# A change to a kernel

A Trainium2 kernel in raw Bass. Each change is traced through the code before it is run; then its result is given, and at the end why.

## The inputs

From the reference program:

~~~python
D_MODEL = 1024
BATCH = 1
SEQ = 512
DEPTH = 2
CHUNK = 64
N_A_LAYERS = max(1, DEPTH // 2)
N_B_LAYERS = DEPTH - N_A_LAYERS
A_HEADS = 16
A_HEAD_DIM = D_MODEL // A_HEADS
A_LEFT_CHUNKS = 8
A_BAND = (A_LEFT_CHUNKS + 1) * CHUNK
A_MAX_REL = 2 * CHUNK
B_HEADS = 16
B_NOPE_DIM = 64
B_ROPE_DIM = 32
B_V_DIM = 64
B_Q_LORA = 384
B_KV_LORA = 256
ROPE_THETA = 10000.0
Q_BLOCK = 128
FFN_DIM = 2816
CONV_WIDTH = 3
NORM_EPS = 1e-6
NEG_INF = -1e30
DEPTH_2 = 1
EPS = 1e-6
DA_HEADS = 8
DA_HEAD_DIM = 64
DA_WIDTH = DA_HEADS * 2 * DA_HEAD_DIM
ML_HEADS = 4
ML_WIDTH = D_MODEL
ML_HEAD_DIM = ML_WIDTH // ML_HEADS
CONV_WIDTH_2 = 4
D_FF = 2816
FFN_RES = 0.5
N_MOD = 9
_drawn_inputs = setup_inputs
def setup_inputs(seed=0):
    out = dict(first_inputs(seed))
    for name, value in second_inputs(seed + 1).items():
        if name != "x":
            out[name + "_2"] = value
    return out
def setup_inputs(seed=0):
    import zlib
    import numpy as np
    out = dict(_drawn_inputs(seed))
    spreads = {}
    factors = {'norm1_g': 8.0,
     'norm2_g': 5.805,
     'kv_mod_b': 8.0,
     'kv_norm_g': 8.0,
     'b_kv_lat_norm_g': 8.0,
     'b_q_norm_g': 8.0,
     'f_conv_b': 6.303,
     'final_g': 2.865,
     'lambda_q1_2': 45.939,
     'lambda_k1_2': 64.0,
     'lambda_q2_2': 14.592,
     'g_subln_2': 50.846,
     'conv_b_2': 8.0,
     'ml_skip_2': 95.714,
     'g_mlnorm_2': 79.021,
     'g_ff2_2': 11.09,
     'g_ff1_2': 5.992}
    for name, (base, spread) in spreads.items():
        noise = np.random.default_rng([zlib.crc32(name.encode()), seed]).standard_normal(out[name].shape)
        drawn = base * np.exp(spread * noise) if base else spread * noise
        out[name] = __import__('jax').numpy.asarray(drawn.astype(out[name].dtype))
    for name, factor in factors.items():
        out[name] = (out[name] * factor).astype(out[name].dtype)
    return out
~~~

## The kernel

This version passes the check below. Parts that the changes do not touch are left out, as marked.

~~~python
from contextlib import ExitStack
import numpy as np
import concourse.bass as bass
from concourse import mybir
F32 = mybir.dt.float32
F32R = mybir.dt.float32r
I32 = mybir.dt.int32
ALU = mybir.AluOpType
ACT = mybir.ActivationFunctionType
AX = mybir.AxisListType
P = 128
D = 1024
DT = D // P
S = 512
ST = S // P
# ... lines 16 to 20 left out
HEADS_A, HD_A = 16, 64
# ... lines 22 to 24 left out
ROPE = 32
ML_HEADS, ML_D = 4, 256
DA_HEADS = 8
# ... lines 28 to 55 left out
def some(value):
    return not isinstance(value, int) or value > 0
class Engine:
# ... lines 59 to 62 left out
    def seen(self, sem):
        return self.n.get(sem.name, 0)
    def next(self, sem, k=1):
        self.n[sem.name] = self.seen(sem) + k
        return self.n[sem.name]
    def up(self, sem):
        self.next(sem)
        return 1
    def tile(self):
        self.ring ^= 1
        return 1 - self.ring
    def skip_tile(self, acc_full):
        self.next(acc_full[self.tile()])
    def repeat(self, count, body, once=(), last_apart=False):
        before = dict(self.n)
        body(0)
        start = dict(self.n)
        fixed = [sem.name for sem in once]
        per = {k: 0 if k in fixed else v - before.get(k, 0) for k, v in start.items()}
        end = count - 1 if last_apart else count
        with self.e.Fori(1, end) as i:
            for k, p in per.items():
                if p:
                    self.n[k] = i * p + before.get(k, 0)
            body(i)
        for k, p in per.items():
            self.n[k] = start[k] + (end - 1) * p
        if last_apart:
            body(count - 1)
# ... lines 92 to 97 left out
def _program(nc, ctx, wstream, mstream, vecs, consts, posn, relrev, wif, x_in, out):
    scratch = nc.dram_tensor("bias_scratch", [HEADS_A, 5 * P], F32, kind="Internal").ap()
    def sem(name):
        return ctx.enter_context(nc.semaphore(name))
# ... lines 102 to 104 left out
    s.const_in = sem("const_in")
# ... lines 106 to 125 left out
    s.rms_ready = sem("rms_ready")
    s.norm_t = sem("norm_t")
    s.x_hi_ready = sem("x_hi_ready")
    s.x_ready = sem("x_ready")
    s.silu_ready = sem("silu_ready")
    s.hid_made = sem("hid_made")
    s.hid_hi_ready = sem("hid_hi_ready")
# ... lines 133 to 138 stand in the diff
    s.pt_full = sem("pt_full")
    s.pt_ready = sem("pt_ready")
    s.o_full = sem("o_full")
    s.o_copied = sem("o_copied")
    s.o_ready = sem("o_ready")
    s.small_ready = sem("small_ready")
    s.angle_ready = sem("angle_ready")
    s.table_ready = sem("table_ready")
    s.rope_out = sem("rope_out")
# ... lines 148 to 176 left out
    s.act_order = sem("act_order")
    s.dve_order = sem("dve_order")
# ... lines 179 to 184 left out
    s.acc_full = pair("acc_full")
    s.acc_taken = pair("acc_taken")
# ... lines 187 to 193 left out
    XH = sb("x_hi", [P, DT, S], F32R)
    XL = sb("x_lo", [P, DT, S], F32R)
# ... lines 196 to 200 left out
    CON = sb("con", [P, NCONST])
# ... lines 202 to 204 left out
    SM = sb("small", [P, 41])
    RS = sb("rms", [P, S])
    RINV = sb("rms_inv", [P, S])
    SQ = sb("squares", [P, 2, S])
    TN = sb("normed", [P, 2, S])
# ... lines 210 to 214 left out
    REV = SQ[0:HEADS_A, :, :].rearrange("p a n -> p (a n)")[:, 0:5 * P]
    _, SLANT = overlay(("pad_s", [P, 32, S], F32), ("slanted", [P, HEADS_A, S], F32))
# ... lines 217 to 227 left out
    _, KC1, QC1, VB1 = overlay(("pad_b", [P, 44, S], F32), ("k_cat1", [P, 2, S], F32), ("q_cat1", [P, 2, S], F32),
                               ("v_b1", [P, S], F32))
    QC, KC, VB = (QC0, QC1), (KC0, KC1), (VB0, VB1)
    QM, KM, VM, XC, XMH, XML, XCH, XCL, WIF = overlay(
        ("q_m", [P, 8, S], F32), ("k_m", [P, 8, S], F32), ("v_m", [P, 8, S], F32), ("x_conv", [P, 8, S], F32),
        ("xm_hi", [P, 2, S], F32R), ("xm_lo", [P, 2, S], F32R), ("xc_hi", [P, 2, S], F32R), ("xc_lo", [P, 2, S], F32R),
        ("w_if", [P, 24, 36], F32))
    _, MB, EM, KST, VST, VTOK, PM, WB, MBD = overlay(
        ("pad_m3", [P, 32, S], F32), ("max_bcast", [P, ML_HEADS, S], F32), ("floor_bcast", [P, ML_HEADS, S], F32),
        ("k_stage", [P, 2, S], F32), ("v_stage", [P, 2, S], F32), ("v_tok", [P, ST, ML_D], F32),
        ("p_m", [P, 2, S], F32), ("w_m", [P, 2, S], F32), ("max_diag", [P, 2, P], F32))
# ... lines 239 to 246 stand in the diff
    STATS = BANK[7]
    def vec(name, j=0, n=1):
        return VEC[:, bass.ds(VEC_AT[name] + j, n)]
    def con(name, rows=P, at=0, n=P):
        a = CONST_AT[name] + at
        return CON[0:rows, a:a + n]
    def f32(ap):
        return ap.bitcast(F32)
    ident, ones = con("ident"), con("ones")
    EPSC, LAM_E, NLAM, SUBG, RSUM, NMAX, NMS, RECP, FAC, SPARE, GCOL = 1, 2, 4, 5, 6, 10, 14, 18, 22, 23, 24
# ... lines 257 to 267 left out
    SCALE_A, SCALE_B, SCALE_D = HD_A ** -0.5, (64 + ROPE) ** -0.5, 64 ** -0.5
    block = ctx.enter_context(nc.Block())
    @block.sync
    def _(eng):
        sp = Engine(eng)
        eng.dma_start(VEC[:], vecs).then_inc(s.const_in, 16)
        eng.dma_start(CON[:], consts).then_inc(s.const_in, 16)
# ... lines 275 to 286 left out
    def _(eng):
# ... lines 288 to 304 left out
    def _(eng):
# ... lines 306 to 308 left out
        def unit():
            slot = slot_of[0]
            slot_of[0] ^= 1
            eng.wait_ge(s.w_split[slot], pe.next(s.w_split[slot]))
            to_release[0] = 1 - slot
            return slot
# ... lines 315 to 323 left out
        def acc_tile():
            b = pe.ring
            pe.ring ^= 1
            if some(pe.seen(s.acc_full[b])):
                eng.wait_ge(s.acc_taken[b], pe.seen(s.acc_full[b]))
            return b
        def full(b, last):
            last.then_inc(s.acc_full[b], pe.up(s.acc_full[b]))
            return s.acc_taken[b], pe.seen(s.acc_full[b])
        def project(slot, xh, xl, nk=8, first=0, wait=None):
            b = acc_tile()
            for k in range(nk):
                if wait:
                    eng.wait_ge(wait, pe.next(wait))
                last = product(BANK[b][:], slot, first + k, xh[:, k, :], xl[:, k, :], k == 0, k == nk - 1)
            return full(b, last)
        def project_steps(slot, xh, xl, nk=8, first=0):
            b = acc_tile()
            for k in range(nk):
                last = product(BANK[b][:], slot, first + k, xh[:, k, :], xl[:, k, :], k == 0, k == nk - 1)
                if k == nk - 1:
                    full(b, last)
                yield
        def token_steps(slot, xh, xl, nk=8, first=0, rest=4):
            b = acc_tile()
            for t in range(ST):
                tok = slice(t * P, (t + 1) * P)
                for k in range(nk):
                    w = slice((first + k) * P, (first + k + 1) * P)
                    release(eng.matmul(BANK[b][:, tok], xh[:, k, tok], WHI[:, slot, w], start=k == 0, stop=False))
                    eng.matmul(BANK[b][:, tok], xl[:, k, tok], WHI[:, slot, w], start=False, stop=False)
                    last = eng.matmul(BANK[b][:, tok], xh[:, k, tok], WLO[:, slot, w], start=False, stop=k == nk - 1)
                    if t == ST - 1 and k == nk - 1:
                        full(b, last)
                    if k % rest == rest - 1:
                        yield
        def advance(steps, n):
            for _ in range(n):
                next(steps, None)
        def ring_taken():
            for b in range(2):
                eng.wait_ge(s.acc_taken[b], pe.seen(s.acc_full[b]))
        def stats(n, count):
            eng.wait_ge(s.sq_ready, pe.next(s.sq_ready))
            eng.matmul(STATS[:], ones, SQ[:, n % 2, :], start=n == 0, stop=n == count - 1).then_inc(s.sq_summed, pe.up(s.sq_summed))
        def ffn():
            def up(i):
                for u in range(4):
                    project(unit(), XH, XL, wait=s.x_ready if u == 0 and isinstance(i, int) else None)
# ... lines 373 to 387 left out
        def out_projection(oh, ol):
# ... lines 389 to 392 left out
            stats(DT - 1, DT)
        def score_ahead(score, b):
            score(b).then_inc(s.sc_full, pe.up(s.sc_full))
        def attention(g, scores, v, probs, turned, ahead, per):
            score, score_next = scores
            def turn(b):
                eng.wait_ge(s.p_ready, pe.next(s.p_ready))
                for c in range(b % 4 + 1):
                    keys = slice(c * P, (c + 1) * P)
                    last = eng.transpose(BANK[5][:, keys], probs[:, b % 2, keys], ident)
                last.then_inc(s.pt_full, pe.up(s.pt_full))
            def values(b):
                e, t = divmod(b, 4)
                eng.wait_ge(s.pt_ready, pe.next(s.pt_ready))
                for c in range(t + 1):
                    last = eng.matmul(BANK[6 + g][64 * e:64 * e + 64, t * P:(t + 1) * P],
                                      v[:, c * P + 64 * e:c * P + 64 * e + 64], turned[:, b % 2, c * P:(c + 1) * P],
                                      start=c == 0, stop=c == t)
                if b == 7:
                    last.then_inc(s.o_full, pe.up(s.o_full))
            if some(pe.seen(s.o_out[g])):
                eng.wait_ge(s.o_out[g], pe.seen(s.o_out[g]))
            pe.next(s.o_out[g])
            for b in range(8):
                advance(ahead, per[b])
                if b:
                    values(b - 1)
                turn(b)
                if b + 3 < 8:
                    score_ahead(score, b + 3)
            if score_next:
                ring_taken()
                for b in range(3):
                    score_ahead(score_next, b)
# ... lines 427 to 433 stand in the diff
        for hd in range(HEADS_A):
            if some(hd - 1):
                eng.wait_ge(s.table_taken, hd - 1)
            eng.matmul(BANK[4 + hd % 2][:], con("flip"), SLANT[:, hd, :], start=True, stop=True).then_inc(s.table_full, pe.up(s.table_full))
        def mod_vector(i):
            if some(pe.seen(s.mod_done)):
                eng.wait_ge(s.mod_done, pe.seen(s.mod_done))
            pe.next(s.mod_done)
            for half in range(2):
                eng.wait_ge(s.macc_ready[half], pe.next(s.macc_ready[half]))
                for n in range(4):
                    last = eng.matmul(BANK[2][:, 4 * half + n:4 * half + n + 1], TN[:, half, n * P:(n + 1) * P], ones[:, 0:1],
                                      start=True, stop=True)
                last.then_inc(s.mod_summed, pe.up(s.mod_summed))
        pe.repeat(M_ADA, mod_vector)
        pe.repeat(NMOD - M_ADA, mod_vector)
        eng.wait_ge(s.mod_done, NMOD)
        eng.wait_ge(s.small_ready, pe.next(s.small_ready))
        eng.matmul(BANK[2][:, 0:2], ones, SM[:, LAM_E:LAM_E + 2], start=True, stop=True).then_inc(s.small_full, pe.up(s.small_full))
        for n in range(DT):
            stats(n, DT)
        def heads_ahead():
            yield from project_steps(unit(), XH, XL)
            yield from project_steps(unit(), XH, XL)
            yield from token_steps(unit(), XH, XL)
        project(unit(), XH, XL, wait=s.x_ready)
        project(unit(), XH, XL)
        advance(token_steps(unit(), XH, XL), 8)
        def score_a(g):
            def score(b):
                e, t = divmod(b, 4)
                rows = slice(64 * e, 64 * e + 64)
                return eng.matmul(BANK[2 + b % 3][:, 0:(t + 1) * P], QA[rows, g, t * P:(t + 1) * P],
                                  KA[rows, g, 0:(t + 1) * P], start=True, stop=True)
# ... lines 468 to 476 left out
        pe.repeat(4, group_a, last_apart=True)
# ... lines 478 to 481 left out
        for u in range(3):
            k_rope = project(unit(), XH, XL, wait=s.x_ready if u == 0 else None)
        for u in range(3):
            project(unit(), XH, XL, wait=s.x_ready if u == 0 else None)
# ... lines 486 to 517 left out
        pe.repeat(4, group_b, last_apart=True)
# ... lines 519 to 536 left out
        pe.repeat(ML_HEADS, head_in, once=(s.x_ready,))
        for b in range(2):
            eng.wait_ge(s.acc_taken[b], pe.seen(s.acc_full[b]))
# ... lines 540 to 550 left out
        for hd in range(ML_HEADS):
            for r, row in enumerate((YN[0:4, 1, :], TN[0:4, 0, :])):
# ... lines 553 to 555 left out
                eng.matmul(BANK[4 + m % 2][:], con("sel", 4, hd * P), row, start=True, stop=True).then_inc(s.bcast_full, pe.up(s.bcast_full))
        def head_cell(i):
            for u in range(2):
                project(unit(), XH, XL)
            eng.wait_ge(s.stage_in, pe.next(s.stage_in, 4))
            for d in range(2):
                for t in range(ST):
                    last = eng.transpose(BANK[5 + d][:, t * P:(t + 1) * P], VST[:, d, t * P:(t + 1) * P], ident)
            last.then_inc(s.vt_full, pe.up(s.vt_full))
            def score(t):
# ... lines 566 to 568 left out
                last.then_inc(s.sc_full, pe.up(s.sc_full))
# ... lines 570 to 572 left out
            for t in range(ST):
                eng.wait_ge(s.pm_ready, pe.next(s.pm_ready))
                keys = PM[:, t % 2, 0:S - t * P]
                eng.matmul(BANK[4][:, t * P:S], ones, keys, start=t == 0, stop=t == ST - 1)
                for n in range(2):
                    last = eng.matmul(BANK[5 + n][:, t * P:S], VTOK[:, t, n * P:(n + 1) * P], keys,
                                      start=t == 0, stop=t == ST - 1)
                last.then_inc(s.num_full, pe.up(s.num_full))
                if t + 2 < ST:
                    score(t + 2)
            for n in range(2):
                stats(n, 2)
        pe.repeat(ML_HEADS, head_cell)
        def merge_b(i):
            for u in range(2):
                project(unit(), XH, XL)
                project(unit(), YH, YL)
# ... lines 590 to 607 stand in the diff
                        last = eng.transpose(BANK[6][:, c * P:(c + 1) * P], AD[:, t % 2, c * P:(c + 1) * P], ident)
                    last.then_inc(s.pt_full, pe.up(s.pt_full))
# ... lines 610 to 628 stand in the diff
                project(unit(), OHC, OLC)
        eng.wait_ge(s.o_ready, pe.next(s.o_ready, DA_HEADS))
        pe.repeat(DT // 2, merge_a)
        eng.wait_ge(s.y_ready, pe.next(s.y_ready, DT))
        out_projection(MH, ML)
        ffn()
    @block.scalar
    def _(eng):
        act = Engine(eng)
        copy = lambda out, in_, **k: eng.activation(out, in_, ACT.Copy, **k)
        eng.dma_start(REV[:, 383:640], relrev).then_inc(s.rev_in, 16)
        eng.wait_ge(s.const_in, 32)
# ... lines 641 to 644 left out
        eng.dma_start(SLANT[:], bass.AP(scratch.tensor, 0, [[1, P], [5 * P, HEADS_A], [1, S]])).then_inc(s.bias_in, 16)
        def mod_load(i):
            for half in range(2):
                if some(act.seen(s.macc_ready[half])):
# ... lines 649 to 651 left out
        act.repeat(NMOD, mod_load)
        eng.wait_ge(s.small_full, act.next(s.small_full))
        eng.activation(SM[:, LAM_E:LAM_E + 2], BANK[2][:, 0:2], ACT.Exp).then_inc(s.lam_exp, act.up(s.lam_exp))
        def square(src, n, mark=None):
            if some(act.seen(s.sq_ready) - 1):
                eng.wait_ge(s.sq_summed, act.seen(s.sq_ready) - 1)
            if mark:
                eng.wait_ge(*mark)
            eng.activation(SQ[:, n % 2, :], src, ACT.Square).then_inc(s.sq_ready, act.up(s.sq_ready))
        def root(width):
            eng.wait_ge(s.sq_summed, act.seen(s.sq_ready))
            eng.activation(RS[:], STATS[:], ACT.Sqrt, scale=1.0 / width, bias=SM[:, EPSC:EPSC + 1]).then_inc(s.rms_ready, act.up(s.rms_ready))
# ... lines 664 to 668 left out
        def modulate(norm):
            shift = mod(NORMS[norm][1])
            for n in range(DT):
                eng.wait_ge(s.norm_t, act.next(s.norm_t))
                eng.activation(YN[:, n % 2, :], TN[:, n % 2, :], ACT.Identity, bias=shift[:, n:n + 1]).then_inc(s.act_order, act.up(s.act_order))
                eng.activation(XH[:, n, :], TN[:, n % 2, :], ACT.Identity, bias=shift[:, n:n + 1]).then_inc(s.x_hi_ready, act.up(s.x_hi_ready))
        def ffn(conv):
            def up(i):
                for u in range(2):
                    b = act.tile()
                    c = act.next(s.acc_full[b])
                    if not conv:
                        eng.wait_ge(s.acc_full[b], c)
                    if conv:
                        eng.wait_ge(s.acc_taken[b], c)
                        eng.activation(SG[:], YG[:], ACT.Silu).then_inc(s.silu_ready, act.up(s.silu_ready))
                    else:
                        eng.activation(SG[:], BANK[b][:], ACT.Silu).then_inc(s.acc_taken[b], 1)
                    b = act.tile()
                    c = act.next(s.acc_full[b])
                    if conv:
                        eng.wait_ge(s.const_in, 32)
                        eng.wait_ge(s.hid_made, act.next(s.hid_made))
                    else:
                        eng.wait_ge(s.const_in, 32)
                        eng.wait_ge(s.acc_taken[b], c)
                    copy(HH[:, 2 * i + u, :], MM[:]).then_inc(s.hid_hi_ready, act.up(s.hid_hi_ready))
# ... lines 696 to 705 left out
        def attention(g, exp, o_hi_last, turned, ahead):
            def turn(b):
                eng.wait_ge(s.pt_full, act.next(s.pt_full))
                copy(turned[:, b % 2, 0:(b % 4 + 1) * P], BANK[5][:, 0:(b % 4 + 1) * P]).then_inc(s.pt_ready, act.up(s.pt_ready))
# ... lines 710 to 726 left out
        def take(dst):
            b = act.tile()
            eng.wait_ge(s.acc_full[b], act.next(s.acc_full[b]))
            copy(dst, BANK[b][:]).then_inc(s.acc_taken[b], 1)
        for dst in (QA, KA, VA):
            take(dst[:, 0, :])
        def group_a(i):
            for g in range(2):
                last = g == 1 and isinstance(i, int) and i == 3
                ahead = {} if last else {1: lambda: take(QA[:, 1 - g, :]), 4: lambda: take(KA[:, 1 - g, :]),
                                         6: lambda: take(VA[:, 1 - g, :])}
                def exp(b):
                    w = (b % 4 + 1) * P
                    return eng.activation(PA[:, b % 2, 0:w], SA[:, b % 2, 0:w], ACT.Exp, bias=SM[:, NMAX + b % 4:NMAX + b % 4 + 1],
                                          accum_out=SM[:, RSUM + b % 4:RSUM + b % 4 + 1])
                first = g == 0 and isinstance(i, int) and i == 0
                attention(g, exp, None if first else OH[:, 2 * i + g - 1, :], PTA, ahead)
        act.repeat(4, group_a, last_apart=True)
# ... lines 745 to 751 left out
        for dst in (CR[:, 0, :], CR[:, 1, :], KRR[:]):
# ... lines 753 to 756 left out
        for dst in (PB[:, 0, :], PB[:, 1, :], PTB[:, 0, :]):
# ... lines 758 to 761 left out
        for j, dst in enumerate((SINM, COSM)):
# ... lines 763 to 802 left out
        def group_b(i):
            for g in range(2):
                last = g == 1 and isinstance(i, int) and i == 3
                ahead = {} if last else {0: lambda: take_queries(1 - g, i + g), 2: lambda: take_heads(KC[1 - g]),
                                         6: lambda: take(VB[1 - g][:])}
                def exp(b):
                    w = (b % 4 + 1) * P
                    return eng.activation(PB[:, b % 2, 0:w], BANK[2 + b % 3][:, 0:w], ACT.Exp, scale=SCALE_B,
                                          bias=SM[:, NMS + b % 4:NMS + b % 4 + 1],
                                          accum_out=SM[:, RSUM + b % 4:RSUM + b % 4 + 1])
                first = g == 0 and isinstance(i, int) and i == 0
                attention(g, exp, None if first else OHB[:, 2 * i + g - 1, :], PTB, ahead)
        act.repeat(4, group_b, last_apart=True)
# ... lines 816 to 826 left out
        def head_in(i):
# ... lines 828 to 836 left out
            for dst in (VM, QM, KM):
                for n in range(2):
# ... lines 839 to 841 left out
                    copy(dst[:, 2 * i + n, :], BANK[b][:]).then_inc(s.acc_taken[b], 1)
        act.repeat(ML_HEADS, head_in)
        eng.wait_ge(s.gate_rows, act.next(s.gate_rows))
        eng.activation(YN[0:4, 1, :], YN[0:4, 1, :], ACT.Exp).then_inc(s.act_order, act.up(s.act_order))
        eng.wait_ge(s.act_order, act.seen(s.act_order))
        eng.activation(YN[0:4, 1, :], YN[0:4, 1, :], ACT.Ln, bias=1.0).then_inc(s.gate_exp, act.up(s.gate_exp))
        eng.wait_ge(s.gcol_full, act.next(s.gcol_full))
        copy(SM[:, GCOL:GCOL + 16], BANK[3][:, 0:16]).then_inc(s.act_order, act.up(s.act_order))
        for hd in range(ML_HEADS):
            for r in range(2):
                eng.wait_ge(s.bcast_full, act.next(s.bcast_full))
                if r == 0:
                    copy(MB[:, hd, :], BANK[4][:]).then_inc(s.bcast_in, act.up(s.bcast_in))
                else:
                    eng.activation(EM[:, hd, :], BANK[5][:], ACT.Exp, scale=-1.0).then_inc(s.bcast_in, act.up(s.bcast_in))
        def head_cell(i):
            for d in range(2):
                copy(KST[:, d, :], KM[:, 2 * i + d, :], scale=ML_D ** -0.5).then_inc(s.stage_in, act.up(s.stage_in))
            if some(act.seen(s.y_made)):
                eng.wait_ge(s.const_in, 32)
                eng.wait_ge(s.y_made, act.seen(s.y_made))
            act.next(s.y_made, 2)
            for d in range(2):
                copy(VST[:, d, :], VM[:, 2 * i + d, :]).then_inc(s.stage_in, act.up(s.stage_in))
            eng.wait_ge(s.vt_full, act.next(s.vt_full))
            for d in range(2):
                copy(VTOK[:, :, d * P:(d + 1) * P], BANK[5 + d][:].rearrange("p (t c) -> p t c", t=ST)).then_inc(s.vt_in, act.up(s.vt_in))
            def decay(t):
                g = SM[:, bass.ds(GCOL + 4 * t + i, 1)]
                eng.wait_ge(s.const_in, 32)
                eng.wait_ge(s.w_arg, act.next(s.w_arg))
                first = eng.activation(WB[:, t % 2, 0:P], MBD[:, t % 2, :], ACT.Exp, scale=-1.0, bias=g)
                if t < ST - 1:
                    first = eng.activation(WB[:, t % 2:t % 2 + 1, P:S - t * P], MB[:, bass.ds(i, 1), (t + 1) * P:S], ACT.Exp,
                                           scale=-1.0, bias=g)
                first.then_inc(s.w_exp, act.up(s.w_exp))
            for t in range(ST):
                decay(t)
            for n in range(2):
                eng.wait_ge(s.hc_ready, act.next(s.hc_ready))
                square(VST[:, n, :], n)
            root(ML_D)
            for n in range(2):
                b = act.tile()
                eng.wait_ge(s.acc_full[b], act.next(s.acc_full[b]))
                eng.activation(WB[:, n, :], BANK[b][:], ACT.Sigmoid).then_inc(s.acc_taken[b], 1)
        act.repeat(ML_HEADS, head_cell)
        eng.wait_ge(s.y_made, DT)
        for n in range(DT):
            copy(YH[:, n, :], QM[:, n, :]).then_inc(s.y_hi_made, act.up(s.y_hi_made))
        def gate_b(i):
            for u in range(2):
                b = act.tile()
                eng.wait_ge(s.acc_full[b], act.next(s.acc_full[b]))
# ... lines 896 to 935 stand in the diff
                eng.wait_ge(s.acc_full[b], act.next(s.acc_full[b]))
                eng.activation(YN[:, u, :], BANK[b][:], ACT.Sigmoid).then_inc(s.acc_taken[b], 1)
                act.skip_tile(s.acc_full)
                eng.wait_ge(s.const_in, 32)
                eng.wait_ge(s.merged_made, act.next(s.merged_made))
                copy(MH[:, 2 * i + u, :], MERG[:, 2 * i + u, :]).then_inc(s.merged_hi, act.up(s.merged_hi))
        act.repeat(DT // 2, gate_a)
# ... lines 943 to 947 left out
    def _(eng):
        dve = Engine(eng)
        stt = eng.scalar_tensor_tensor
        def col(a, j=0, n=1):
            return SM[:, a + j:a + j + n]
        eng.memset(SM[:, 0:1], 0.0).then_inc(s.dve_order, dve.up(s.dve_order))
        eng.memset(col(EPSC), EPS).then_inc(s.eps_set, dve.up(s.eps_set))
        eng.wait_ge(s.const_in, 32)
# ... lines 956 to 961 left out
        def mod_vector(cond):
            def body(i):
                for half in range(2):
                    eng.wait_ge(s.mod_in[half], dve.next(s.mod_in[half], 16))
                    if some(dve.seen(s.mod_summed) - 1 + half):
                        eng.wait_ge(s.mod_summed, dve.seen(s.mod_summed) - 1 + half)
                    eng.tensor_scalar(TN[:, half, :], MRAW[:, half, 0, :], CACT[:, cond:cond + 1], None, ALU.mult).then_inc(s.dve_order, dve.up(s.dve_order))
                    mark = s.dve_order, dve.seen(s.dve_order)
                    for k in range(1, DT):
                        eng.wait_ge(*mark)
                        last = stt(TN[:, half, :], MRAW[:, half, k, :], CACT[:, cond + k:cond + k + 1], TN[:, half, :],
                                   ALU.mult, ALU.add)
                        if k < DT - 1:
                            last.then_inc(s.dve_order, dve.up(s.dve_order))
                            mark = s.dve_order, dve.seen(s.dve_order)
# ... lines 977 to 979 left out
                eng.tensor_tensor(MOD[:, bass.ds(v * DT, DT)], BANK[2][:, 0:DT], vec("mod_b", v * DT, DT), ALU.add).then_inc(s.mod_done, dve.up(s.mod_done))
# ... lines 981 to 984 left out
        for j, (g, _, scale) in enumerate(NORMS.values()):
            stt(GAIN[:, j, :], mod(scale), 1.0, vec(g, 0, DT), ALU.add, ALU.mult).then_inc(s.dve_order, dve.up(s.dve_order))
        for v in (GATES["ff1"], GATES["ff2"]):
            eng.tensor_scalar(mod(v), mod(v), 0.5, None, ALU.mult).then_inc(s.dve_order, dve.up(s.dve_order))
            mark = s.dve_order, dve.seen(s.dve_order)
# ... lines 990 to 999 left out
        def inverse():
            eng.wait_ge(s.rms_ready, dve.next(s.rms_ready))
            eng.reciprocal(RINV[:], RS[:]).then_inc(s.dve_order, dve.up(s.dve_order))
            eng.wait_ge(s.dve_order, dve.seen(s.dve_order))
        def low(dst, src, hi):
            return eng.tensor_tensor(dst, src, f32(hi), ALU.subtract)
# ... lines 1006 to 1015 left out
        def conv(dst, src, names, j, mark=None):
# ... lines 1017 to 1026 left out
        def ffn(gate, layer=None):
            def up(i):
                for u in range(2):
                    j = 2 * i + u
                    if layer is not None:
                        names = [f"cw{layer}_{t}" for t in range(3)] + [f"cb{layer}"]
                        b = dve.tile()
                        eng.wait_ge(s.acc_full[b], dve.next(s.acc_full[b]))
                        conv(YG[:], BANK[b][:], names, j).then_inc(s.acc_taken[b], 1)
                        b = dve.tile()
                        eng.wait_ge(s.acc_full[b], dve.next(s.acc_full[b]))
                        conv(YV[:], BANK[b][:], names, j + FT).then_inc(s.acc_taken[b], 1)
                        mark = s.acc_taken[b], dve.seen(s.acc_full[b])
                        eng.wait_ge(*mark)
                        eng.wait_ge(s.silu_ready, dve.next(s.silu_ready))
                        eng.tensor_tensor(MM[:], SG[:], YV[:], ALU.mult).then_inc(s.hid_made, dve.up(s.hid_made))
                        mark = s.hid_made, dve.seen(s.hid_made)
                    else:
                        b = dve.tile()
                        c = dve.next(s.acc_full[b])
                        eng.wait_ge(s.acc_taken[b], c)
                        b = dve.tile()
                        eng.wait_ge(s.acc_full[b], dve.next(s.acc_full[b]))
                        eng.wait_ge(s.hid_ready, dve.seen(s.hid_ready))
                        eng.tensor_tensor(MM[:], BANK[b][:], SG[:], ALU.mult).then_inc(s.acc_taken[b], 1)
                    eng.wait_ge(s.hid_hi_ready, dve.next(s.hid_hi_ready))
                    low(HL[:, bass.ds(j, 1), :], MM[:].rearrange("p (a n) -> p a n", a=1), HH[:, bass.ds(j, 1), :]).then_inc(s.hid_ready, dve.up(s.hid_ready))
# ... lines 1054 to 1090 left out
        def group_a(i):
            for g in range(2):
# ... lines 1093 to 1104 left out
                first = g == 0 and isinstance(i, int)
# ... lines 1106 to 1114 left out
        for _ in range(3):
# ... lines 1116 to 1142 left out
        for _ in range(3):
            dve.skip_tile(s.acc_full)
        def rope(out, raw, cos, sin, t1, t2, rows=P):
            b = dve.tile()
            eng.wait_ge(s.acc_full[b], dve.next(s.acc_full[b]))
            eng.tensor_tensor(t1, raw, cos, ALU.mult).then_inc(s.dve_order, dve.up(s.dve_order))
            eng.tensor_tensor(t2, BANK[b][0:rows, :], sin, ALU.mult).then_inc(s.acc_taken[b], 1)
            mark = s.acc_taken[b], dve.seen(s.acc_full[b])
            eng.wait_ge(*mark)
            eng.tensor_tensor(out, t1, t2, ALU.add).then_inc(s.rope_out, dve.up(s.rope_out))
            eng.wait_ge(s.rope_out, dve.seen(s.rope_out))
# ... lines 1154 to 1168 left out
        def group_b(i):
            for g in range(2):
# ... lines 1171 to 1173 left out
                first = g == 0 and isinstance(i, int)
# ... lines 1175 to 1190 left out
        def head_in(i):
            for u in range(2):
# ... lines 1193 to 1197 left out
                mark = s.conv_m, dve.seen(s.conv_m)
# ... lines 1199 to 1226 left out
        def head_cell(i):
            def argument(t):
                eng.tensor_tensor(MBD[:, t % 2:t % 2 + 1, :], MB[:, bass.ds(i, 1), t * P:(t + 1) * P],
                                          con("tri").rearrange("p (a n) -> p a n", a=1), ALU.add).then_inc(s.w_arg, dve.up(s.w_arg))
            def weigh(t):
                eng.wait_ge(s.sc_full, dve.next(s.sc_full))
# ... lines 1233 to 1240 left out
            eng.wait_ge(s.num_full, dve.next(s.num_full, ST))
            one = lambda ap: ap.rearrange("p (a n) -> p a n", a=1)
            stt(one(RS[:]), one(BANK[4][:]), -1.0, EM[:, bass.ds(i, 1), :], ALU.mult, ALU.max).then_inc(s.dve_order, dve.up(s.dve_order))
            eng.wait_ge(s.dve_order, dve.seen(s.dve_order))
            eng.tensor_tensor(RS[:], BANK[4][:], RS[:], ALU.max).then_inc(s.dve_order, dve.up(s.dve_order))
            eng.wait_ge(s.dve_order, dve.seen(s.dve_order))
            eng.reciprocal(RINV[:], RS[:]).then_inc(s.dve_order, dve.up(s.dve_order))
            eng.wait_ge(s.dve_order, dve.seen(s.dve_order))
            for n in range(2):
                eng.tensor_tensor(VST[:, n, :], BANK[5 + n][:], RINV[:], ALU.mult).then_inc(s.hc_ready, dve.up(s.hc_ready))
            inverse()
            for n in range(2):
                j = 2 * i + n
                eng.tensor_scalar(YN[:, n:n + 1, :], XC[:, bass.ds(j, 1), :], vec("skip", j), None, ALU.mult).then_inc(s.dve_order, dve.up(s.dve_order))
                eng.tensor_tensor(TN[:, n, :], VST[:, n, :], RINV[:], ALU.mult).then_inc(s.dve_order, dve.up(s.dve_order))
                eng.wait_ge(s.dve_order, dve.seen(s.dve_order))
                stt(TN[:, n, :], TN[:, n, :], vec("mlnorm", j), YN[:, n, :], ALU.mult, ALU.add).then_inc(s.dve_order, dve.up(s.dve_order))
# ... lines 1258 to 1260 left out
                eng.wait_ge(s.acc_taken[b], c)
                eng.tensor_tensor(QM[:, bass.ds(j, 1), :], TN[:, n:n + 1, :], WB[:, n:n + 1, :], ALU.mult).then_inc(s.y_made, dve.up(s.y_made))
        dve.repeat(ML_HEADS, head_cell)
        for n in range(DT):
            eng.wait_ge(s.y_hi_made, dve.next(s.y_hi_made))
            low(YL[:, n, :], QM[:, n, :], YH[:, n, :]).then_inc(s.y_ready, dve.up(s.y_ready))
        def merge_b(i):
            for u in range(2):
                b = dve.tile()
                c = dve.next(s.acc_full[b])
                eng.wait_ge(s.acc_taken[b], c)
                b = dve.tile()
                eng.wait_ge(s.acc_full[b], dve.next(s.acc_full[b]))
# ... lines 1274 to 1287 stand in the diff
                        masked_max(BANK[2 + m], t, m, SCALE_D)
                def difference(t):
                    w, m = (t + 1) * P, 2 * (t % 2)
                    eng.wait_ge(s.p_raw, dve.next(s.p_raw, 2))
                    eng.reciprocal(col(RECP, m, 2), col(RSUM, m, 2)).then_inc(s.dve_order, dve.up(s.dve_order))
                    eng.wait_ge(s.dve_order, dve.seen(s.dve_order))
                    eng.tensor_tensor(col(FAC), col(RECP, m + 1), col(NLAM), ALU.mult).then_inc(s.dve_order, dve.up(s.dve_order))
                    eng.wait_ge(s.dve_order, dve.seen(s.dve_order))
                    eng.tensor_scalar(PD[:, m + 1, 0:w], PD[:, m + 1, 0:w], col(FAC), None, ALU.mult).then_inc(s.dve_order, dve.up(s.dve_order))
# ... lines 1297 to 1312 stand in the diff
                b = dve.tile()
                c = dve.next(s.acc_full[b])
                eng.wait_ge(s.acc_taken[b], c)
                b = dve.tile()
                eng.wait_ge(s.acc_full[b], dve.next(s.acc_full[b]))
                eng.tensor_tensor(TN[:, u, :], BANK[b][:], YN[:, u, :], ALU.mult).then_inc(s.acc_taken[b], 1)
                eng.wait_ge(s.acc_taken[b], dve.seen(s.acc_full[b]))
                eng.tensor_tensor(MERG[:, j, :], MERG[:, j, :], TN[:, u:u + 1, :], ALU.add).then_inc(s.merged_made, dve.up(s.merged_made))
                eng.wait_ge(s.merged_hi, dve.next(s.merged_hi))
                low(ML[:, j, :], MERG[:, j, :], MH[:, j, :]).then_inc(s.y_ready, dve.up(s.y_ready))
        dve.repeat(DT // 2, merge_a)
        out_update(GATES["mix"])
        inverse()
        modulate("ff2")
        ffn(GATES["ff2"])
        inverse()
        for n in range(DT):
            stt(H[:, n, :], H[:, n, :], vec("final_2", n), RINV[:], ALU.mult, ALU.mult).then_inc(s.out_tile, dve.up(s.out_tile))
# ... lines 1331 to 1339 left out
def _pack(tiles):
    out = np.zeros((1, P, UNIT), np.float32)
    for j, t in enumerate(tiles):
# ... lines 1343 to 1433 left out
    put("cos_da", np.tile(np.cos(ang).T, (4, 1)).astype(np.float32))
    put("sin_da", np.tile(np.sin(ang).T, (4, 1)).astype(np.float32))
# ... lines 1436 to 1458 left out
~~~

## The check

Each version is built for the chip and then run in the instruction-level simulator with its race detector on. The run must end, and the outputs must be finite and agree with the reference within bounds. A version can fail by a data race, a semaphore race, a deadlock, NaN or inf, wrong values, a read of memory that it has not written, or a refusal by the build. The simulator fills memory that was never written with NaN and refuses most reads of bytes that still belong to an earlier tile.

## Change 1, to the kernel above

~~~diff
--- before.py
+++ after.py
@@ -133,6 +133,9 @@
     s.hid_ready = sem("hid_ready")
     s.down_full = sem("down_full")
     s.sc_full = sem("sc_full")
+    s.o_raw_ready = sem("o_raw_ready")
+    s.o_sq_ready = sem("o_sq_ready")
+    s.o_inv_ready = sem("o_inv_ready")
     s.nm_ready = sem("nm_ready")
     s.p_raw = sem("p_raw")
     s.p_ready = sem("p_ready")
@@ -239,8 +242,8 @@
     _, YH, YL, MERG = overlay(("pad_y", [P, 8, S], F32), ("y_hi", [P, 8, S], F32R), ("y_lo", [P, 8, S], F32R),
                               ("merged", [P, 8, S], F32))
     OHC, OLC, QD, KD, VD, AD, _, PD, PTD, QRAW, T1, ORAW = overlay(
-        ("o_hi_c", [P, 8, S], F32R), ("o_lo_c", [P, 8, S], F32R), ("q_d", [P, S], F32), ("k_d", [P, S], F32),
-        ("v_d", [P, S], F32), ("a_d", [P, 2, S], F32), ("pad_d", [P, 11, S], F32), ("p_d", [P, 4, S], F32),
+        ("o_hi_c", [P, 8, S], F32R), ("o_lo_c", [P, 8, S], F32R), ("q_d", [P, 2, S], F32), ("k_d", [P, 2, S], F32),
+        ("v_d", [P, 2, S], F32), ("a_d", [P, 2, S], F32), ("pad_d", [P, 8, S], F32), ("p_d", [P, 4, S], F32),
         ("pt_d", [P, S], F32), ("qk_raw", [P, 2, S], F32), ("rope_t", [P, 2, S], F32), ("o_raw", [P, S], F32))
     _, MH, ML = overlay(("pad_w", [P, 32, S], F32), ("merged_hi", [P, 8, S], F32R), ("merged_lo", [P, 8, S], F32R))
     BANK = [ctx.enter_context(nc.psum_tensor(f"bank{b}", [P, S], F32)) for b in range(8)]
@@ -427,7 +430,8 @@
             values(7)
         def rotate(perm, raw, mark):
             b = acc_tile()
-            eng.wait_ge(*mark)
+            if mark:
+                eng.wait_ge(*mark)
             full(b, eng.matmul(BANK[b][:], perm, raw, start=True, stop=True))
         eng.wait_ge(s.const_in, 32)
         eng.wait_ge(s.bias_in, 16)
@@ -590,18 +594,44 @@
         eng.wait_ge(s.y_ready, pe.next(s.y_ready, DT))
         pe.repeat(DT // 2, merge_b)
         pe.next(s.rope_out, 5)
+        def head_stats():
+            b = acc_tile()
+            if some(pe.seen(s.o_sq_ready)):
+                eng.wait_ge(s.o_sq_ready, pe.seen(s.o_sq_ready))
+            full(b, eng.matmul(BANK[b][:], ones, SQ[:, 0, :], start=True, stop=True))
+        def scores_d(g, t):
+            for e in range(2):
+                rows = slice(64 * e, 64 * e + 64)
+                eng.matmul(BANK[2 + 2 * (t % 2) + e][:, 0:(t + 1) * P], QD[rows, g, t * P:(t + 1) * P],
+                           KD[rows, g, 0:(t + 1) * P], start=True, stop=True).then_inc(s.sc_full, pe.up(s.sc_full))
+        def first_scores_d(g):
+            eng.wait_ge(s.rope_out, pe.next(s.rope_out, 2))
+            scores_d(g, 0)
+            scores_d(g, 1)
+        project(unit(), XH, XL)
+        project(unit(), XH, XL)
+        rotate(con("perm_da"), QRAW[:, 0, :], None)
+        rotate(con("perm_da"), QRAW[:, 1, :], None)
+        advance(token_steps(unit(), XH, XL), 8)
+        first_scores_d(0)
         def head_d(i):
             for g in range(2):
-                for j in range(2):
-                    rotate(con("perm_da"), QRAW[:, j, :], project(unit(), XH, XL))
-                advance(token_steps(unit(), XH, XL), 8)
-                ring_taken()
-                eng.wait_ge(s.rope_out, pe.next(s.rope_out, 2))
-                def scores(t):
-                    for e in range(2):
-                        rows = slice(64 * e, 64 * e + 64)
-                        eng.matmul(BANK[2 + 2 * (t % 2) + e][:, 0:(t + 1) * P], QD[rows, t * P:(t + 1) * P],
-                                          KD[rows, 0:(t + 1) * P], start=True, stop=True).then_inc(s.sc_full, pe.up(s.sc_full))
+                first = g == 0 and isinstance(i, int) and i == 0
+                final = g == 1 and isinstance(i, int) and i == DA_HEADS // 2 - 1
+                def ahead(t):
+                    if t == 0 and not final:
+                        project(unit(), XH, XL)
+                    if t == 1:
+                        head_stats()
+                        pe.next(s.o_sq_ready)
+                        if not final:
+                            advance(keys_ahead, 5)
+                    if t == 2 and not final:
+                        advance(keys_ahead, 3)
+                        rotate(con("perm_da"), QRAW[:, 0, :], None)
+                    if t == 3 and not final:
+                        rotate(con("perm_da"), QRAW[:, 1, :], None)
+                        advance(token_steps(unit(), XH, XL), 8)
                 def turn(t):
                     eng.wait_ge(s.p_ready, pe.next(s.p_ready))
                     for c in range(t + 1):
@@ -610,19 +640,29 @@
                 def values(t):
                     eng.wait_ge(s.pt_ready, pe.next(s.pt_ready))
                     for c in range(t + 1):
-                        last = eng.matmul(BANK[7][:, t * P:(t + 1) * P], VD[:, c * P:(c + 1) * P],
+                        last = eng.matmul(BANK[7][:, t * P:(t + 1) * P], VD[:, g, c * P:(c + 1) * P],
                                           PTD[:, c * P:(c + 1) * P], start=c == 0, stop=c == t)
                     if t == ST - 1:
                         last.then_inc(s.o_full, pe.up(s.o_full))
-                scores(0)
-                scores(1)
+                keys_ahead = iter(()) if final else keys_steps()
                 for t in range(ST):
+                    ahead(t)
+                    if t == 1:
+                        if not first:
+                            eng.wait_ge(s.o_raw_ready, pe.seen(s.o_raw_ready))
+                        pe.next(s.o_raw_ready)
+                    if t:
+                        values(t - 1)
                     turn(t)
                     if t + 2 < ST:
-                        scores(t + 2)
-                    values(t)
-                stats(0, 1)
-        pe.repeat(DA_HEADS // 2, head_d)
+                        scores_d(g, t + 2)
+                if not final:
+                    first_scores_d(1 - g)
+                values(ST - 1)
+        def keys_steps():
+            yield from project_steps(unit(), XH, XL)
+        pe.repeat(DA_HEADS // 2, head_d, last_apart=True)
+        head_stats()
         def merge_a(i):
             for u in range(2):
                 project(unit(), XH, XL)
@@ -896,40 +936,66 @@
                 eng.activation(YN[:, u, :], BANK[b][:], ACT.Sigmoid).then_inc(s.acc_taken[b], 1)
                 act.skip_tile(s.acc_full)
         act.repeat(DT // 2, gate_b)
+        def exps_d(t):
+            w = (t + 1) * P
+            for e in range(2):
+                m = 2 * (t % 2) + e
+                eng.wait_ge(s.nm_ready, act.next(s.nm_ready))
+                eng.activation(PD[:, m, 0:w], BANK[2 + m][:, 0:w], ACT.Exp, scale=SCALE_D,
+                               bias=SM[:, NMS + m:NMS + m + 1], accum_out=SM[:, RSUM + m:RSUM + m + 1]).then_inc(s.p_raw, act.up(s.p_raw))
+        def output_d():
+            eng.wait_ge(s.o_full, act.seen(s.o_full))
+            copy(ORAW[:], BANK[7][:]).then_inc(s.o_raw_ready, 1)
+            eng.wait_ge(s.o_raw_ready, act.seen(s.o_raw_ready))
+            eng.activation(SQ[:, 0, :], ORAW[:], ACT.Square).then_inc(s.o_sq_ready, 1)
+        def root_d():
+            b = act.tile()
+            eng.wait_ge(s.acc_full[b], act.next(s.acc_full[b]))
+            eng.activation(RS[:], BANK[b][:], ACT.Sqrt, scale=1.0 / P, bias=SM[:, EPSC:EPSC + 1]).then_inc(s.acc_taken[b], 1)
+        def normed_d(j):
+            eng.wait_ge(s.const_in, 32)
+            eng.wait_ge(s.norm_t, act.seen(s.norm_t))
+            copy(OHC[:, j, :], TN[:, 0, :]).then_inc(s.x_hi_ready, act.up(s.x_hi_ready))
+        for j in range(2):
+            take(QRAW[:, j, :])
+        act.skip_tile(s.acc_full)
+        act.skip_tile(s.acc_full)
+        take(VD[:, 0, :])
         def head_d(i):
             for g in range(2):
-                for j in range(2):
-                    b = act.tile()
-                    eng.wait_ge(s.acc_full[b], act.next(s.acc_full[b]))
-                    copy(QRAW[:, j, :], BANK[b][:]).then_inc(s.acc_taken[b], 1)
-                    act.skip_tile(s.acc_full)
-                b = act.tile()
-                eng.wait_ge(s.acc_full[b], act.next(s.acc_full[b]))
-                copy(VD[:], BANK[b][:]).then_inc(s.acc_taken[b], 1)
-                def exps(t):
-                    w = (t + 1) * P
-                    for e in range(2):
-                        m = 2 * (t % 2) + e
-                        eng.wait_ge(s.nm_ready, act.next(s.nm_ready))
-                        eng.activation(PD[:, m, 0:w], BANK[2 + m][:, 0:w], ACT.Exp, scale=SCALE_D,
-                                               bias=SM[:, NMS + m:NMS + m + 1], accum_out=SM[:, RSUM + m:RSUM + m + 1]).then_inc(s.p_raw, act.up(s.p_raw))
+                first = g == 0 and isinstance(i, int) and i == 0
+                final = g == 1 and isinstance(i, int) and i == DA_HEADS // 2 - 1
                 def turn(t):
                     eng.wait_ge(s.pt_full, act.next(s.pt_full))
                     copy(PTD[:, 0:(t + 1) * P], BANK[6][:, 0:(t + 1) * P]).then_inc(s.pt_ready, act.up(s.pt_ready))
-                exps(0)
-                for t in range(ST):
-                    if t + 1 < ST:
-                        exps(t + 1)
-                    turn(t)
-                eng.wait_ge(s.o_full, act.next(s.o_full))
-                copy(ORAW[:], BANK[7][:]).then_inc(s.act_order, act.up(s.act_order))
-                mark = s.act_order, act.seen(s.act_order)
-                square(ORAW[:], 0, mark)
-                root(P)
-                eng.wait_ge(s.const_in, 32)
-                eng.wait_ge(s.norm_t, act.next(s.norm_t))
-                copy(OHC[:, 2 * i + g, :], TN[:, 0, :]).then_inc(s.x_hi_ready, act.up(s.x_hi_ready))
-        act.repeat(DA_HEADS // 2, head_d)
+                exps_d(0)
+                if not first:
+                    output_d()
+                act.next(s.o_full)
+                act.next(s.o_raw_ready)
+                exps_d(1)
+                if not final:
+                    take(QRAW[:, 0, :])
+                turn(0)
+                exps_d(2)
+                root_d()
+                turn(1)
+                exps_d(3)
+                if not final:
+                    take(QRAW[:, 1, :])
+                turn(2)
+                if not final:
+                    act.skip_tile(s.acc_full)
+                    act.skip_tile(s.acc_full)
+                    take(VD[:, 1 - g, :])
+                if not first:
+                    normed_d(2 * i + g - 1)
+                act.next(s.norm_t)
+                turn(3)
+        act.repeat(DA_HEADS // 2, head_d, last_apart=True)
+        output_d()
+        root_d()
+        normed_d(DA_HEADS - 1)
         def gate_a(i):
             for u in range(2):
                 b = act.tile()
@@ -1274,14 +1340,28 @@
                 eng.tensor_tensor(MERG[:, bass.ds(2 * i + u, 1), :], BANK[b][:].rearrange("p (a n) -> p a n", a=1),
                                             YN[:, u:u + 1, :], ALU.mult).then_inc(s.acc_taken[b], 1)
         dve.repeat(DT // 2, merge_b)
+        def rope_d(dst, j):
+            rope(dst, QRAW[:, j, :], con("cos_da", n=S), con("sin_da", n=S), T1[:, 0, :], T1[:, 1, :])
+        def skip_projections(n):
+            for _ in range(n):
+                dve.skip_tile(s.acc_full)
+        def normed_d():
+            b = dve.tile()
+            eng.wait_ge(s.acc_taken[b], dve.next(s.acc_full[b]))
+            eng.reciprocal(RINV[:], RS[:]).then_inc(s.o_inv_ready, 1)
+            eng.wait_ge(s.o_inv_ready, dve.seen(s.o_inv_ready))
+            stt(TN[:, 0, :], ORAW[:], col(SUBG), RINV[:], ALU.mult, ALU.mult).then_inc(s.norm_t, dve.up(s.norm_t))
+        def rest_d(j):
+            eng.wait_ge(s.x_hi_ready, dve.seen(s.x_hi_ready))
+            low(OLC[:, bass.ds(j, 1), :], TN[:, 0:1, :], OHC[:, bass.ds(j, 1), :]).then_inc(s.o_ready, dve.up(s.o_ready))
+        skip_projections(2)
+        rope_d(QD[:, 0, :], 0)
+        rope_d(KD[:, 0, :], 1)
+        skip_projections(1)
         def head_d(i):
             for g in range(2):
-                for j, dst in enumerate((QD, KD)):
-                    b = dve.tile()
-                    c = dve.next(s.acc_full[b])
-                    eng.wait_ge(s.acc_taken[b], c)
-                    rope(dst[:], QRAW[:, j, :], con("cos_da", n=S), con("sin_da", n=S), T1[:, 0, :], T1[:, 1, :])
-                dve.skip_tile(s.acc_full)
+                first = g == 0 and isinstance(i, int) and i == 0
+                final = g == 1 and isinstance(i, int) and i == DA_HEADS // 2 - 1
                 def maxima(t):
                     for e in range(2):
                         m = 2 * (t % 2) + e
@@ -1297,16 +1377,32 @@
                     eng.wait_ge(s.dve_order, dve.seen(s.dve_order))
                     stt(AD[:, t % 2, 0:w], PD[:, m, 0:w], col(RECP, m), PD[:, m + 1, 0:w], ALU.mult, ALU.add).then_inc(s.p_ready, dve.up(s.p_ready))
                 maxima(0)
-                for t in range(ST):
-                    if t + 1 < ST:
-                        maxima(t + 1)
-                    difference(t)
-                inverse()
-                stt(TN[:, 0, :], ORAW[:], col(SUBG), RINV[:], ALU.mult, ALU.mult).then_inc(s.norm_t, dve.up(s.norm_t))
-                eng.wait_ge(s.x_hi_ready, dve.next(s.x_hi_ready))
-                j = 2 * i + g
-                low(OLC[:, bass.ds(j, 1), :], TN[:, 0:1, :], OHC[:, bass.ds(j, 1), :]).then_inc(s.o_ready, dve.up(s.o_ready))
-        dve.repeat(DA_HEADS // 2, head_d)
+                maxima(1)
+                difference(0)
+                maxima(2)
+                difference(1)
+                maxima(3)
+                difference(2)
+                if not final:
+                    skip_projections(1)
+                if first:
+                    dve.skip_tile(s.acc_full)
+                else:
+                    normed_d()
+                dve.next(s.o_inv_ready)
+                if not final:
+                    skip_projections(1)
+                    rope_d(QD[:, 1 - g, :], 0)
+                difference(3)
+                if not final:
+                    rope_d(KD[:, 1 - g, :], 1)
+                    skip_projections(1)
+                if not first:
+                    rest_d(2 * i + g - 1)
+                dve.next(s.x_hi_ready)
+        dve.repeat(DA_HEADS // 2, head_d, last_apart=True)
+        normed_d()
+        rest_d(DA_HEADS - 1)
         def merge_a(i):
             for u in range(2):
                 j = bass.ds(2 * i + u, 1)
~~~

### Trace

1. Hunks in order.
 - Three new semaphores: o_raw_ready, o_sq_ready, o_inv_ready.
 - Overlay: q_d, k_d, v_d go from one slot to two, pad_d from 11 to 8.
 - `rotate` takes an optional mark.
 - PE: `head_stats` in a ring bank, projections for the next head interleaved, `values(t - 1)` before `turn(t)`, first scores of the next head before `values(3)`, last body apart.
 - ACT: `output_d`, `root_d`, `normed_d` deferred by one head.
 - : `normed_d` and `rest_d` deferred the same way, with two ropes for the next head between them.

2. Overlay space. Before, p_d started at 16+1+1+1+2+11 = 32 slots; now 16+2+2+2+2+8 = 32. Does the growth reach MERG? MERG follows pad_y, y_hi and y_lo at slots 24..31, if the overlays share a base. a_d now ends at 24, so pad_d covers MERG exactly. The new slots lie over y_lo, whose last readers are merge_b's matmuls. QD, KD and VD writes wait on later PE tiles.

3. Ring order per ordinary head.
 - PE: Q project, stats, K project, rotate Q, rotate K, V.
 - ACT: take Q, root_d, take K, skip, skip, take V.
 - DVE: skip, skip or normed_d, skip, rope Q, rope K, skip.
 All three make six in the same order. The prologue is five on each (PE project, project, rotate, rotate, V). The final head makes one, and one follows the loop. The total is 5+42+1+1 = 49. The old total was 40, so parity flips afterwards. Does that matter? Each engine toggles 49 times and later code takes banks by `tile()`. A body makes 12, so the Fori body keeps its parity.

4. Weight slots. Units: 3 in the prologue, 6 in body(0), 6 in each of trips 1 and 2, 3 in body(3): 24 as before. Six per body keeps the slot parity. `keys_steps` yields eight times and is advanced 5+3, so `full` is reached. `token_steps` yields 4×2 = 8, advanced 8.

5. `rotate(..., None)`. Who guarantees QRAW? Call the prologue banks r, r', r, r', r. Rotate 0 takes bank r, whose `acc_tile` waits for the take into QRAW[0]; rotate 1 does the same on r'. In a head Q is r', S is r, K is r', rQ is r, rK is r', V is r. K's `acc_tile` waited for the take of Q, and rotate K itself waits for the take of K. Overwrite: take Q in the next head needs PE's Q tile, which waited for rope K's increment, later on DVE than both raw reads.

6. Counters under `repeat`. o_raw_ready: PE seen is 0 in head 0 with no wait, 1 in head 1; ACT's first copy raises it to 1. ACT's `seen` is 1 there too, since `act.next` ran in head 0. o_sq_ready: head 0 waits for nothing, head 1 for 1, the trailing `head_stats` for 8; `output_d` runs 7+1 = 8 times. o_inv_ready: DVE advances it in every head, so head 1 waits for 1. rope_out: 2 in the prologue, 4 in each of three bodies, 2 in the last, 16 on both sides.

7. norm_t and x_hi_ready. The waiting sides advance in every head (`act.next(s.norm_t)`, `dve.next(s.x_hi_ready)`), two per body, and 8 increments arrive in all. The producers use `dve.up` and `act.up`, once in body(0) but twice later, so the producers' own tallies end two low, as does DVE's tally of o_ready. Does a producer wait on its own tally? No printed line does. DVE's modulate is left out, so this remains a small doubt. PE's o_ready wait takes 8, and 8 increments come.

8. The dummy stats of head 0. `head_stats` reads SQ[:, 0, :] with no wait, after head_cell's squares filled it and PE waited for their sq_ready. The values are finite, and root_d writes RS, which no one reads in head 0. The next SQ[0] write is `output_d` in head 1; ACT passed root_d's acc_full wait before it.

9. Bank 7 and ORAW. values(0) of head h waits for o_raw_ready, the copy of head h-1. ORAW is overwritten in the next head only after ACT's norm_t wait, which follows DVE's read. RS is protected by the same wait. DVE's wait on acc_taken for the stats tile puts root_d, and so the ORAW copy, first. Later `stats` into bank 7 follow `head_stats`' o_sq_ready wait, which follows the last copy.

10. Banks 2..6, PD, AD, PTD. The next head's scores 0 and 1 overwrite banks 2..5 after turn(3), which waited for p_ready(3); the exponentials of t=2 and 3 are therefore read. exps_d(0) of the next head writes PD only after maxima of those scores. AD[0] and AD[1] were read by turns before these scores; the Trainium skill's TensorE page says matmuls complete in program order. Bank 6: values(t-1) waits for pt_ready(t-1) before turn(t) writes, and PTD is rewritten only after the pt_full that follows values(t-1).

11. VD, with `ring_taken` removed. Ordinary head: stats uses bank r, so its `acc_tile` waits for the V take before values(0). Final head: there is no Q tile, so stats falls on r' and waits for rope K instead. Is VD[:, 1, :] unordered there? PE has already waited for pt_ready of head 6's turn(3), an ACT copy after `take(VD[:, 1 - g, :])`. The Trainium skill's PSUM page gives ScalarE's queue as strict FIFO, which by itself does not state completion. The kernel's `decay` raises w_exp only on its second activation while both write WB for DVE, so the increment of a later ACT instruction already has to cover an earlier write. In addition o_sq_ready is waited for. The suspicion closes on those lines.

12. QD/KD reuse. Rope writes index 1-g in head h after difference(2); head h-1's scores on that index precede head h's turns on PE. Reads wait for rope_out.

13. Cycle search, middle head.
 - PE Q tile needs the previous rope K, already required by first_scores_d.
 - ACT exps_d(0), then o_full of head h-1; that needs ACT's earlier turn(3). Met.
 - ACT take Q precedes turn(0), and PE projects Q before turn(0).
 - PE stats needs output_d, before turn(0) on ACT. root_d comes before turn(1), as stats does on PE.
 - exps_d(3) needs scores 3, issued after turn(1); take K needs K's last three steps, which follow.
 - PE V needs rope Q, which needs normed_d (root_d done) and rotate Q in ahead(2). None needs V.
 - turn(3) needs difference(3), after rope Q. rope K needs rotate K, issued before turn(3). first_scores_d then passes, and values(3) needs only ACT's turn(3), behind norm_t.
 The final head drops these tiles on all engines together. No cycle appears.

14. After the loop. MH[4] lies over PTD; ACT waited for the last o_full. ML[1] lies over ORAW; DVE has read it, and ACT's square preceded root_d. square/stats and root/inverse are removed in pairs, so sq_ready, sq_summed and rms_ready stay balanced. New operands stay legal: F32 matmul into PSUM, ACT reading PSUM, DVE with SBUF inputs at partition 0.

15. Weighing. No certain fault was found. The riskiest new access is the final head's read of VD[:, 1, :] without the bank-r wait, closed by `eng.wait_ge(s.pt_ready, ...)` of the preceding head's values(3) after ACT's later copy. What remains is the unprinted use of the short producer tallies. The forecast is a pass.

Verdict before the run: it passes the check (chance of passing: 86 in 100).

### Result

The version passed the check.

## Why change 1 passed

A near version failed with a data race:

~~~text
RaceCondition: Single-core race (core 0)
READ(o_raw) without proper synchronization with prior op WRITE(o_raw) which is Activation instruction #909, but this READ is only synchronized with Activation instructions through #906.
Prior Instruction I-8864 : ACT Activation wait:S[o_full]>=17 out=[dt.float32@o_raw_set:[[512, 128], [1, 512]]] in=[dt.float32@bank7_set:[[512, 128], [1, 512]], 0, 1, 0] func=ActivationFunctionType.Copy  update:S[o_copied]++1
Current Instruction I-8866 : ACT Activation wait:S[o_copied]>=13 out=[dt.float32@squares_set:[[1024, 128], [1, 512]]] in=[dt.float32@o_raw_set:[[512, 128], [1, 512]], 0, 1, 0] func=ActivationFunctionType.Square  update:S[o_sq_ready]++1
~~~

From that version to this one:

~~~diff
--- before.py
+++ after.py
@@ -134,5 +134,7 @@
     s.down_full = sem("down_full")
     s.sc_full = sem("sc_full")
+    s.o_raw_ready = sem("o_raw_ready")
     s.o_sq_ready = sem("o_sq_ready")
+    s.o_inv_ready = sem("o_inv_ready")
     s.nm_ready = sem("nm_ready")
     s.p_raw = sem("p_raw")
@@ -648,6 +650,6 @@
                     if t == 1:
                         if not first:
-                            eng.wait_ge(s.o_copied, pe.seen(s.o_copied))
-                        pe.next(s.o_copied)
+                            eng.wait_ge(s.o_raw_ready, pe.seen(s.o_raw_ready))
+                        pe.next(s.o_raw_ready)
                     if t:
                         values(t - 1)
@@ -660,5 +662,4 @@
         def keys_steps():
             yield from project_steps(unit(), XH, XL)
-        pe.next(s.o_copied, 16)
         pe.repeat(DA_HEADS // 2, head_d, last_apart=True)
         head_stats()
@@ -945,6 +946,6 @@
         def output_d():
             eng.wait_ge(s.o_full, act.seen(s.o_full))
-            copy(ORAW[:], BANK[7][:]).then_inc(s.o_copied, act.up(s.o_copied))
-            eng.wait_ge(s.o_copied, act.seen(s.o_copied))
+            copy(ORAW[:], BANK[7][:]).then_inc(s.o_raw_ready, 1)
+            eng.wait_ge(s.o_raw_ready, act.seen(s.o_raw_ready))
             eng.activation(SQ[:, 0, :], ORAW[:], ACT.Square).then_inc(s.o_sq_ready, 1)
         def root_d():
@@ -972,4 +973,5 @@
                     output_d()
                 act.next(s.o_full)
+                act.next(s.o_raw_ready)
                 exps_d(1)
                 if not final:
@@ -1347,6 +1349,6 @@
             b = dve.tile()
             eng.wait_ge(s.acc_taken[b], dve.next(s.acc_full[b]))
-            eng.reciprocal(RINV[:], RS[:]).then_inc(s.dve_order, dve.up(s.dve_order))
-            eng.wait_ge(s.dve_order, dve.seen(s.dve_order))
+            eng.reciprocal(RINV[:], RS[:]).then_inc(s.o_inv_ready, 1)
+            eng.wait_ge(s.o_inv_ready, dve.seen(s.o_inv_ready))
             stt(TN[:, 0, :], ORAW[:], col(SUBG), RINV[:], ALU.mult, ALU.mult).then_inc(s.norm_t, dve.up(s.norm_t))
         def rest_d(j):
@@ -1388,4 +1390,5 @@
                 else:
                     normed_d()
+                dve.next(s.o_inv_ready)
                 if not final:
                     skip_projections(1)
~~~

The fragile place is ACT's wait on its own copy in `output_d`. The function runs once in `body(0)`, because head 0 skips it, but twice in each loop trip. `repeat` takes its step from `body(0)`, so a tally raised inside `output_d` falls short.

This version raises a fresh semaphore with a plain `1` and runs `act.next(s.o_raw_ready)` in every head. The first Square therefore waits for 1, a body adds 2, and the last waits for 8, which only the copy just issued can complete.

The near version used `act.up(s.o_copied)` on a semaphore already in use. Its message shows the copy with `S[o_full]>=17` and the Square with `S[o_copied]>=13`, so this is the first `output_d`. PE's removed `pe.next(s.o_copied, 16)` puts the real count at 16 before that copy. The wait for 13 was already met and ordered nothing. The 12 before it is likely 6 from each earlier attention phase, counted by the same `repeat` rule; those lines are left out.

`o_inv_ready`, with `dve.next` in every head, removes the same shortfall from `dve_order` around the reciprocal. No run shows that one alone.

The rule comes from the code (`repeat`) and the message: where a same-engine read relies on a wait, the wait must not be one that increments older than the write can already meet.

On a chip. No chip run of this version is shown, and a pass in the simulator leaves that open.

The trace in hindsight. The forecast was right. Step 6 decided it: it checked that ACT's `seen` is 1 at the first `output_d` and that `o_inv_ready` advances in every head. Step 7 described the mechanism of the near failure, tallies "once in body(0) but twice later", on `norm_t` and `x_hi_ready`, but did not name it as the reason for the new semaphores. Step 15 ranked the VD read as riskiest, while the near run broke at ORAW. Step 7's doubt about DVE's `modulate` rested on left-out lines; the pass shows the short tallies harmless in the simulator. The overlay base assumed in step 2 is also unprinted.

To carry over. When work is deferred by one pass of a loop whose counter steps are learned from its first body, recount every semaphore that the deferred part both raises and waits on: its tally must advance in the skipped pass too, and start from the semaphore's real value.
